# A change to a kernel

A Trainium2 kernel in raw Bass. Each change is traced through the code before it is run; then its result is given, and at the end why.

## The inputs

From the reference program:

~~~python
D_MODEL = 1024
BATCH = 1
SEQ = 128
DEPTH = 2
DEC_BATCH = 1
DEC_SEQ = 256
PAST_LEN = 128
GRID_W = 64
HEAD_DIM = 64
NA_HEADS = 4
NA_WIDTH = NA_HEADS * HEAD_DIM
NA_WIN_ROWS = 8
NA_WIN_COLS = 16
NA_QBLK_COLS = 16
NA_KBLK_COLS = NA_QBLK_COLS + NA_WIN_COLS
SC_WIDTH = 256
DA_HEADS = 4
DA_DIM = 64
DA_QK_WIDTH = 2 * DA_HEADS * DA_DIM
DA_V_WIDTH = DA_HEADS * 2 * DA_DIM
MIX_WIDTH = NA_WIDTH + SC_WIDTH + DA_V_WIDTH
IN_WIDTH = 3 * NA_WIDTH + 3 * SC_WIDTH + 2 * DA_QK_WIDTH + DA_V_WIDTH
IN_SPLITS = (NA_WIDTH, 2 * NA_WIDTH, 3 * NA_WIDTH,
             3 * NA_WIDTH + SC_WIDTH, 3 * NA_WIDTH + 2 * SC_WIDTH, 3 * NA_WIDTH + 3 * SC_WIDTH,
             3 * NA_WIDTH + 3 * SC_WIDTH + DA_QK_WIDTH, 3 * NA_WIDTH + 3 * SC_WIDTH + 2 * DA_QK_WIDTH)
QBLK = 128
ROPE_BASE = 10000.0
N_EXPERTS = 16
N_EXPERT_GROUPS = 4
EXPERTS_PER_GROUP = N_EXPERTS // N_EXPERT_GROUPS
TOP_K = 2
D_EXPERT = 256
DEEPNORM_ALPHA = (2 * DEPTH) ** 0.25
LN_EPS = 1e-5
def setup_inputs(seed: int = 0) -> dict:
    key = jax.random.key(seed)
    def nrm(i, shape, std):
        return jax.random.normal(jax.random.fold_in(key, i), shape, jnp.float32) * std
    D = D_MODEL
    return {
        "x_prompt": nrm(0, (BATCH, SEQ, D), 1.0),
        "x_sample": nrm(1, (DEC_BATCH, DEC_SEQ, D), 1.0),
        "cache_na_k": nrm(2, (DEC_BATCH, DEPTH, PAST_LEN, NA_HEADS, HEAD_DIM), 1.0),
        "cache_na_v": nrm(3, (DEC_BATCH, DEPTH, PAST_LEN, NA_HEADS, HEAD_DIM), 1.0),
        "cache_da_k": nrm(4, (DEC_BATCH, DEPTH, PAST_LEN, 2 * DA_HEADS, DA_DIM), 1.0),
        "cache_da_v": nrm(5, (DEC_BATCH, DEPTH, PAST_LEN, DA_HEADS, 2 * DA_DIM), 1.0),
        "c": nrm(6, (DEC_BATCH, D), 1.0),
        "c_ctx": nrm(7, (D,), 1.0),
        "w_mod": nrm(8, (DEPTH, D, 6 * D), 0.5 * D ** -0.5),
        "b_mod": nrm(9, (DEPTH, 6 * D), 0.02),
        "w_in": nrm(10, (DEPTH, D, IN_WIDTH), D ** -0.5),
        "na_rel_bias": nrm(11, (DEPTH, NA_HEADS, 2 * NA_WIN_ROWS - 1, 2 * NA_WIN_COLS - 1), 0.1),
        "sc_conv_w": nrm(12, (DEPTH, 3, SC_WIDTH), 3 ** -0.5),
        "sc_conv_b": nrm(13, (DEPTH, SC_WIDTH), 0.02),
        "da_lambda": nrm(14, (DEPTH, 4, DA_DIM), 0.1),
        "da_norm_g": 1.0 + nrm(15, (DEPTH, 2 * DA_DIM), 0.02),
        "w_out": nrm(16, (DEPTH, MIX_WIDTH, D), DEEPNORM_BETA * MIX_WIDTH ** -0.5),
        "ln1_g": 1.0 + nrm(17, (DEPTH, D), 0.02),
        "ln1_b": nrm(18, (DEPTH, D), 0.02),
        "w_router": nrm(19, (D, N_EXPERTS), D ** -0.5),
        "b_router": nrm(20, (N_EXPERTS,), 0.01),
        "moe_w1": nrm(21, (DEPTH, N_EXPERTS, D, D_EXPERT), D ** -0.5),
        "moe_w3": nrm(22, (DEPTH, N_EXPERTS, D, D_EXPERT), D ** -0.5),
        "moe_w2": nrm(23, (DEPTH, N_EXPERTS, D_EXPERT, D), DEEPNORM_BETA * D_EXPERT ** -0.5),
        "ln2_g": 1.0 + nrm(24, (DEPTH, D), 0.02),
        "ln2_b": nrm(25, (DEPTH, D), 0.02),
    }
def setup_inputs(seed=0):
    import zlib
    import numpy as np
    out = dict(_drawn_inputs(seed))
    spreads = {}
    factors = {'cache_na_k': 7.546,
     'cache_na_v': 6.631,
     'na_rel_bias': 64.0,
     'sc_conv_b': 30.94,
     'da_lambda': 4.216,
     'da_norm_g': 28.77,
     'b_router': 2.704}
    for name, (base, spread) in spreads.items():
        noise = np.random.default_rng([zlib.crc32(name.encode()), seed]).standard_normal(out[name].shape)
        drawn = base * np.exp(spread * noise) if base else spread * noise
        out[name] = __import__('jax').numpy.asarray(drawn.astype(out[name].dtype))
    for name, factor in factors.items():
        out[name] = (out[name] * factor).astype(out[name].dtype)
    return out
~~~

## The kernel

This version passes the check below. Parts that the changes do not touch are left out, as marked.

~~~python
from contextlib import ExitStack
import numpy as np
import concourse.bass as bass
from concourse import mybir
ALU = mybir.AluOpType
ACT = mybir.ActivationFunctionType
AX = mybir.AxisListType
F32 = mybir.dt.float32
BF16 = mybir.dt.bfloat16
U32 = mybir.dt.uint32
P = 128
D = 1024
KC = D // P
DEPTH = 2
TILES = 3
T = TILES * P
LAT = 2 * P
GRID_W = 64
DA_HEADS = 4
NA_HEADS = 4
DH = 64
E = 16
# ... lines 23 to 30 left out
SCALE = DH ** -0.5
# ... lines 32 to 40 left out
COLS = BLOCKS + 1
# ... lines 42 to 45 left out
VALUES = 3
# ... lines 47 to 55 left out
SLOT_BANK = {"A": 0, "B": 2, "C": 4, "D": 6, "E": 7}
STEPS = [("da", h, t) for h in range(DA_HEADS) for t in range(TILES)] + \
        [("na", h, t) for h in range(NA_HEADS) for t in range(TILES)]
N_STEPS = len(STEPS)
MIX_DELAY = 4
# ... lines 61 to 69 stand in the diff
            order.append(("rope", n - 1))
    return order
def projected(n):
    return (n % VALUES, n // VALUES) if n < KEY0 else (VALUES + (n - KEY0) // 2, (n - KEY0) % 2)
# ... lines 74 to 79 stand in the diff
    jobs += [(("score", 0), "A"), (("score", 1), "B")]
    mixes = 0
    for i, (kind, h, t) in enumerate(STEPS):
        if i + 2 < N_STEPS:
            jobs.append((("score", i + 2), "ABC"[(i + 2) % 3]))
        jobs.append((("probT", i), "D"))
        if i > 0:
            last, g, u = STEPS[i - 1]
            if u == 0:
                jobs.append((("out", last, g), "E"))
            if last == "da" and u == 2:
                jobs.append((("mod", 2 + g), "D"))
        if mixes < DA_HEADS and i == 3 * mixes + 2 + MIX_DELAY:
            jobs.append((("mixT", mixes), "D"))
# ... lines 94 to 100 stand in the diff
    for name, slot in jobs:
        assert name not in plan, name
        plan[name] = (slot, turn[slot])
        turn[slot] += 1
    return plan, turn
def hybrid_step_kernel(nc, walls, experts_in, x_in, cond_in, cache_in, bias_in, conv_in, lam_in, lamc_in, gain_in,
                       ln_in, router_in, brouter_in, bmod_in, bmod1_in, const_in,
                       y_prompt, y_sample, new_na_k, new_na_v, new_da_k, new_da_v):
    plan, turns = psum_plan()
# ... lines 110 to 112 left out
    with ExitStack() as ctx:
        def sb(name, shape, dt=F32):
            return ctx.enter_context(nc.sbuf_tensor(name, shape, dt))
        def sem(name):
            return ctx.enter_context(nc.semaphore(name))
# ... lines 118 to 128 left out
        bias = attn[:, 0:1536].rearrange("p (h s c) -> p h s c", h=NA_HEADS, s=6)
        probs = attn[:, 1536:3840].rearrange("p (b m k) -> p b m k", b=3, m=2)
        probT = attn[:, 3840:4608].rearrange("p (b k t) -> p b k t", b=2, k=3)
        mod2_b = attn[:, 0:4096].rearrange("p (c v d) -> p c v d", c=2, v=2)
        gate_b = sb("gate_b", [P, 2, D])
        ln_b = sb("ln_b", [P, 2, D])
        wide = sb("wide", [P, 1280])
        mrow = sb("mrow", [P, 4, 256])
        bmod1 = sb("bmod1", [P, DEPTH, 2, KC])
        modT = sb("modT", [P, 2, 2, KC])
# ... lines 139 to 161 left out
        stats = sb("stats", [P, 6, 2, 6])
        mv = sb("mv", [P, 6, 2])
        lnv = sb("lnv", [P, 6, 3])
        half = sb("half", [P, 4])
# ... lines 166 to 177 left out
        psum = ctx.enter_context(nc.psum_tensor("psum", [P, 8, 512], F32))
# ... lines 179 to 183 left out
        xn = act_a
        h2 = shared[:, 0:3072].rearrange("p (t d) -> p t d", t=TILES)
        mix = tail[:, 0:TILES * D].rearrange("p (c t) -> p c t", c=8)
        hT = act_b.rearrange("p (k t) -> p k t", k=KC)
# ... lines 188 to 198 left out
        full = {s: sem(f"full_{s}") for s in SLOT_BANK}
        free = {s: sem(f"free_{s}") for s in SLOT_BANK}
# ... lines 201 to 204 left out
        ln_in_s = sem("ln_in")
# ... lines 206 to 219 stand in the diff
        max_ready, prob_ready, av_done = sem("max_ready"), sem("prob_ready"), sem("av_done")
        ms_ready, rms_ready, on_ready, mix_sc = sem("ms_ready"), sem("rms_ready"), sem("on_ready"), sem("mix_sc")
        y_half = sem("y_half")
        h2_ready, h2_stored = sem("h2_ready"), sem("h2_stored")
# ... lines 224 to 238 left out
        def bank(name, n=1):
            b = SLOT_BANK[plan[name][0]]
            return psum[:, b:b + n, :] if n > 1 else psum[:, b, :]
        def claim(eng, L, name):
            slot, turn = plan[name]
            eng.wait_ge(free[slot], L * turns[slot] + turn + 1)
        def produced(ins, name):
            ins.then_inc(full[plan[name][0]], 1)
        def await_product(eng, L, name):
            slot, turn = plan[name]
            eng.wait_ge(full[slot], L * turns[slot] + turn + 1)
        def read_out(ins, name):
            ins.then_inc(free[plan[name][0]], 1)
        def await_read(eng, L, name):
            slot, turn = plan[name]
            eng.wait_ge(free[slot], L * turns[slot] + turn + 2)
        def before_last(L):
            return L.with_bounds(min_val=0, max_val=DEPTH - 2)
        def chain(eng, done):
            at = [0]
            def restart():
                at[0] = 0
                eng.sem_clear(done)
            def link(ins):
                at[0] += 1
                ins.then_inc(done, 1)
# ... lines 265 to 271 stand in the diff
        def stop_here(eng, name):
            eng.sem_inc(passed[name], 1)
        block = ctx.enter_context(nc.Block())
        @block.sync
        def _(sp):
# ... lines 277 to 280 left out
            sp.dma_start(bmod1[:, :, :, :], bmod1_in).then_inc(const_in_s, 16)
# ... lines 282 to 287 left out
            with sp.Fori(0, DEPTH) as L:
# ... lines 289 to 324 left out
                for m in range(1, PAIRS):
# ... lines 326 to 339 left out
                    with sp.Else():
                        if m > 1:
                            sp.wait_ge(pair_done, L * STAGES + (m + 1))
                        for q in buffers:
                            sp.sem_inc(up_in[q], 16)
                            sp.sem_inc(down_in[q], 16)
        @block.tensor
        def _(pe):
# ... lines 348 to 355 left out
            def mod_vector(L, v):
                claim(pe, L, ("mod", v))
                column_groups(bank(("mod", v))[:, 0:256], range(4), lambda g: item(L, MODS0 + 4 * (v - 2) + g))
                pe.drain().then_inc(full[plan[("mod", v)][0]], 1)
# ... lines 360 to 372 left out
            def first_mods_T(layer):
                pe.wait_ge(mod1_rows, layer + 1)
                for v in range(2):
                    for c in range(2):
                        ins = pe.transpose(ps_mod1T[:, v, c, :], mrow1[:, v, c * P:(c + 1) * P], ident)
                ins.then_inc(mod1T_full, 1)
# ... lines 379 to 381 left out
            def project(L, n, w):
# ... lines 383 to 386 left out
                if n < KEY0 and n % VALUES == 0:
                    await_read(pe, L, ("hT", part))
# ... lines 389 to 401 left out
            def rope(L, c):
                await_read(pe, L, ("proj", KEY0 + c))
                claim(pe, L, ("rope", c))
                src = kT[:, c, :] if c < 4 else qT[:, c - 4, :]
                ins = pe.matmul(bank(("rope", c))[:, 0:LAT], swap, src[:, P:P + LAT], start=True, stop=True)
                produced(ins, ("rope", c))
            def score(L, i):
                kind, h, t = STEPS[i]
# ... lines 410 to 432 left out
            def prob_transposes(L, i):
                kind, h, t = STEPS[i]
# ... lines 435 to 437 left out
            def attend(L, i):
                kind, h, t = STEPS[i]
# ... lines 440 to 458 left out
                if t == 2:
                    pe.drain().then_inc(full[plan[name][0]], 1)
            def out_proj(L, t):
# ... lines 462 to 478 left out
                if t == 2:
                    pe.drain().then_inc(full[plan[name][0]], 1)
                else:
                    produced(ins, name)
            def router_T(L, t):
                pe.wait_ge(h2_ready, 3 * L + t + 1)
                claim(pe, L, ("h2T", t))
                transposes(("h2T", t), KC, lambda k: h2[:, t, :].rearrange("p (a k) -> p a k", k=KC)[:, :, k])
            def router(L, t):
                await_read(pe, L, ("h2T", t))
# ... lines 489 to 560 left out
            for s in SLOT_BANK:
                pe.sem_inc(free[s], 1)
            for s in (pair_done, xT_full, up_full, hidT_full, down_full):
                pe.sem_inc(s, 1)
# ... lines 565 to 568 left out
            with pe.Fori(0, DEPTH) as L:
                w = {}
                for kind, n in projection_order():
                    if kind == "hT":
                        pe.wait_ge(pre_xn, 3 * L + n + 1)
                        claim(pe, L, (kind, n))
# ... lines 575 to 581 stand in the diff
                transposes("cacheT", 6, lambda c: cache[:, c * P:(c + 1) * P])
                for n in range(KEY0 + 9, KEY0 + 12):
                    await_read(pe, L, ("proj", n))
                claim(pe, L, "kout")
# ... lines 586 to 589 left out
                for i, (kind, h, t) in enumerate(STEPS):
# ... lines 591 to 597 left out
                    if mixes < DA_HEADS and i == 3 * mixes + 2 + MIX_DELAY:
                        pe.wait_ge(on_ready, 4 * L + mixes + 1)
                        claim(pe, L, ("mixT", mixes))
                        transposes(("mixT", mixes), 3, lambda k: on[:, k, :])
                        mixes += 1
                attend(L, N_STEPS - 1)
# ... lines 604 to 624 stand in the diff
                place = bank("place")
                for t in range(TILES):
                    for s in range(t + 1):
                        pe.matmul(place[:, t * E:(t + 1) * E], ones if s < t else utri, maskb[:, s * E:(s + 1) * E],
                                  start=(s == 0), stop=(s == t), skip_group_check=True)
                for t in range(TILES):
# ... lines 631 to 636 stand in the diff
                    ins = pe.matmul(bank("index")[:, 0:2 * COLS], sel[:, n, :],
                                    where[:, n, :, :].rearrange("p a b -> p (a b)"),
                                    start=(n == 0), stop=(n == 2 * TILES - 1))
                produced(ins, "index")
# ... lines 641 to 656 left out
        def _(act):
            restart, link = chain(act, act_done)
            copy = ACT.Copy
            def pre_normalise(layer, t):
# ... lines 661 to 680 stand in the diff
                piece, piece_half = PIECES[item]
                await_product(act, L, name)
                if piece in V_COL:
                    col = V_COL[piece] + 256 * piece_half
                    ins = act.activation(v_sb[:, part, col:col + 256], bank(name)[:, 0:256], copy)
                elif piece in KCH:
                    ins = act.activation(kT[:, KCH[piece] + 2 * piece_half + part, 0:T], bank(name)[:, 0:T], copy)
                else:
                    ins = act.activation(qT[:, QCH[piece] + 2 * piece_half + part, :], bank(name)[:, 0:T], copy,
                                         scale=SCALE if piece in ("daq", "naq") else 1.0)
# ... lines 691 to 693 left out
            act.activation(conds[:, 0, :, :], condv[:, :, :], ACT.Exp, scale=-1.0).then_inc(cond_exp, 1)
            for s in (xT_ready, up_exp, hidT_ready):
                act.sem_inc(s, 1)
            act.sem_inc(yo_ready, 2)
            act.sem_inc(yo_stored, 32)
# ... lines 699 to 712 stand in the diff
                act.activation(lams[:, 2:4], lams[:, 0:2], ACT.Exp).then_inc(lam_exp, 1)
                await_product(act, L, "cacheT")
                read_out(act.activation(kT[:, :, 384:512], bank("cacheT", 2).rearrange("p a b -> p (a b)")[:, 0:768]
                                        .rearrange("p (c t) -> p c t", c=6), copy), "cacheT")
                await_product(act, L, "kout")
# ... lines 718 to 723 left out
                def exps(i):
                    kind, h, t = STEPS[i]
                    nk = P if t == 0 else 384
                    act.wait_ge(max_ready, N_STEPS * L + i + 1)
                    if i >= 3:
                        await_product(act, L, ("probT", i - 3))
                    n = 2 if kind == "da" else 1
                    for m in range(n):
                        src = bank(("score", i), 2)[:, m, 0:nk]
# ... lines 733 to 735 left out
                def probT_out(i):
                    kind, h, t = STEPS[i]
                    n = 1 if t == 0 else 3
                    name = ("probT", i)
                    await_product(act, L, name)
# ... lines 741 to 744 left out
                def head_out(i):
                    kind, h, t = STEPS[i]
                    name = ("out", kind, h)
                    await_product(act, L, name)
# ... lines 749 to 760 left out
                def mod_store(h):
                    act.wait_ge(mrow_ready, 4 * L + h + 1)
                    for c in range(2):
                        act.dma_start(mod_d[c, h, :].rearrange("(g n) -> g n", g=4),
                                      mrow[c:c + 97:32, h, :]).then_inc(mod_stored, 16)
                exps(0)
                mixes = 0
                for i in range(N_STEPS):
# ... lines 769 to 775 left out
                    if mixes < DA_HEADS and i == 3 * mixes + 2 + MIX_DELAY:
                        name = ("mixT", mixes)
                        await_product(act, L, name)
# ... lines 779 to 781 left out
                def h2T_out(t):
                    name = ("h2T", t)
                    await_product(act, L, name)
                    read_out(act.activation(hT[:, :, t * P:(t + 1) * P],
                                            bank(name, 2).rearrange("p a (b q) -> p (a b) q", q=P), copy), name)
                    act.wait_ge(h2_ready, 3 * L + t + 1)
                    act.dma_start(h2_d[t * P:(t + 1) * P, :], h2[:, t, :]).then_inc(h2_stored, 16)
                def logit_exps(t):
# ... lines 790 to 806 stand in the diff
                h2T_out(2)
# ... lines 808 to 816 left out
                def up_exps(i):
                    act.wait_ge(up_full, i + 1)
                    act.wait_ge(hid_ready, i)
                    act.activation(silu, psD[:, 0:DE], ACT.Exp, scale=-1.0).then_inc(up_exp, 1)
# ... lines 821 to 824 left out
                def block_out(after, j):
# ... lines 826 to 829 left out
                    act.dma_start(moe_d[bass.ds(j * P, P), :], yo).then_inc(yo_stored, 16)
# ... lines 831 to 841 left out
                act.wait_ge(gates_ready, L + 1)
# ... lines 843 to 857 stand in the diff
            act.wait_ge(x_out, 48)
            act.wait_ge(state_out, 64 * DEPTH + 16)
        @block.vector
        def _(dve):
            restart, link = chain(dve, dve_done)
            tt, ts, stt = dve.tensor_tensor, dve.tensor_scalar, dve.scalar_tensor_tensor
            def norm_stats(L, n, src):
                for half_n in range(2):
                    ins = dve.bn_stats(stats[:, n % 3, half_n, :], src[:, 512 * half_n:512 * half_n + 512])
                    link(ins)
                dve.bn_aggr(mv[:, n % 3, :], stats[:, n % 3, :, :].rearrange("p a b -> p (a b)")).then_inc(stats_ready, 1)
            def pre_stats(t):
                for half_n in range(2):
                    ins = dve.bn_stats(stats[:, 3 + t, half_n, :], x[:, t, 512 * half_n:512 * half_n + 512])
                    link(ins)
                dve.bn_aggr(mv[:, 3 + t, :], stats[:, 3 + t, :, :].rearrange("p a b -> p (a b)")).then_inc(pre_mv, 1)
            def mod_out(L, v):
                name = ("mod", v)
# ... lines 876 to 882 stand in the diff
            link(dve.memset(tab[:, T_NONE:T_NONE + 1], 0.0))
            dve.sem_inc(hid_ready, 1)
            dve.sem_inc(gained, 1)
            dve.sem_inc(silu_step, 3)
            link(dve.memset(condT[:, :, :], 0.0))
            link(dve.memset(half[:, 0:3], -0.5))
            dve.memset(half[:, 3:4], EPS).then_inc(cond_ready, 1)
            dve.wait_ge(cond_in_s, 16)
            dve.wait_ge(cond_exp, 1)
            link(ts(conds[:, 1, :, :], conds[:, 0, :, :], 1.0, None, ALU.add))
            link(dve.reciprocal(conds[:, 0, :, :], conds[:, 1, :, :]))
            tt(condT[:, :, 0:2], condv[:, :, :].rearrange("p c k -> p k c"),
               conds[:, 0, :, :].rearrange("p c k -> p k c"), ALU.mult).then_inc(cond_ready, 1)
            dve.wait_ge(x_in_s[0], 16)
            pre_stats(0)
            def first_mods_rows(layer):
                dve.wait_ge(mod1_full, layer + 1)
                dve.tensor_copy(mrow1[:, :, :], ps_mod1).then_inc(mod1_rows, 1)
            def first_mods_out(layer, b):
                dve.wait_ge(mod1T_full, layer + 1)
                for c in range(2):
                    for v in range(2):
                        ins = tt(modT[:, c, v, :].rearrange("p (g h) -> p g h", h=2),
                                 ps_mod1T[:, v, :, c::32].rearrange("p h g -> p g h"),
                                 b[:, v, :].rearrange("p (g h) -> p g h", h=2), ALU.add)
                ins.then_inc(mod1_biased, 1)
                dve.wait_ge(mod1_biased, layer + 1)
                ts(modT[:, :, 1, :], modT[:, :, 1, :], 1.0, None, ALU.add).then_inc(mod1_ready, 1)
            first_mods_rows(0)
            dve.wait_ge(const_in_s, 32)
            first_mods_out(0, bmod1[:, 0, :, :])
            for t in (1, 2):
                dve.wait_ge(x_in_s[t], 16)
                pre_stats(t)
            dve.wait_ge(router_in_s, 48)
            dve.tensor_copy(constb[:, 0:P], wide[:, 0:P]).then_inc(constb_ready, 1)
            dve.memset(constb[:, P:2 * P], 1.0).then_inc(constb_ready, 1)
            dve.tensor_copy(constb[:, 2 * P:3 * P], wide[:, P:2 * P]).then_inc(constb_ready, 1)
# ... lines 921 to 937 stand in the diff
                    dve.tensor_reduce(lams[:, a:a + 1], wide[:, 64 * a:64 * a + 64], AX.X, ALU.add).then_inc(lam_dot, 1)
                dve.wait_ge(lam_dot, 2 * L + 2)
                for c in range(8):
                    name = ("rope", c)
                    await_product(dve, L, name)
                    src = (kT[:, c, :] if c < 4 else qT[:, c - 4, :])[:, P:P + LAT]
# ... lines 944 to 946 left out
                    tt(src, src, wide[:, 0:LAT], ALU.add).then_inc(roped, 1)
# ... lines 948 to 952 left out
                def row_max(i):
                    kind, h, t = STEPS[i]
                    nk = P if t == 0 else 384
                    name = ("score", i)
                    await_product(dve, L, name)
# ... lines 958 to 968 left out
                def probabilities(i):
                    kind, h, t = STEPS[i]
# ... lines 971 to 974 left out
                    if kind == "da":
# ... lines 976 to 978 left out
                        stt(p[:, 0, :], p[:, 0, :], r[:, 0:1], p[:, 1, :], ALU.mult, ALU.subtract).then_inc(prob_ready, 1)
                    else:
                        link(dve.reciprocal(r[:, 0:1], rsum[:, i % 3, 0:1]))
                        ts(p[:, 0, :], p[:, 0, :], r[:, 0:1], None, ALU.mult).then_inc(prob_ready, 1)
                def head_scale(h):
                    dve.wait_ge(rms_ready, 4 * L + h + 1)
                    if h:
                        await_product(dve, L, ("mixT", h - 1))
# ... lines 987 to 989 left out
                    dve.sem_inc(on_ready, 1)
                def conv(c):
# ... lines 992 to 998 left out
                    dve.sem_inc(mix_sc, 1)
# ... lines 1000 to 1011 left out
                def residual(t, tmp):
# ... lines 1013 to 1021 stand in the diff
                    await_product(dve, L, name)
                    ins = tt(wide[:, 0:D], bank(name, 2).rearrange("p a b -> p (a b)"), gate_b[:, min(t, 1), :], ALU.mult)
                    read_out(ins, name)
# ... lines 1025 to 1027 left out
                def last_residual(half_n):
# ... lines 1029 to 1031 left out
                    else:
                        await_product(dve, L, name)
# ... lines 1034 to 1037 left out
                    else:
                        read_out(ins, name)
                        await_read(dve, L, name)
                    link(stt(x[:, t, c], x[:, t, c], ALPHA, wide[:, c], ALU.mult, ALU.add))
                    link(dve.bn_stats(stats[:, (3 + 2 * t) % 3, half_n, :], x[:, t, c]))
                    if half_n == 1:
# ... lines 1044 to 1056 stand in the diff
                dve.wait_ge(mod2_in, 16 * (L + 1))
                modulate(0)
                first_residual(1)
                last_residual(0)
                first_gain(1)
# ... lines 1062 to 1071 stand in the diff
                    return rt[:, n, :].rearrange("p (g j) -> p g j", j=4)
                def ranks(val, n_out, a, b):
# ... lines 1074 to 1084 left out
                for t in range(TILES):
                    await_read(dve, L, ("logit", t))
# ... lines 1087 to 1091 left out
                link(ts(v16(4), v16(4), 2.0, None, ALU.is_lt))
                link(tt(v16(5), v16(4), v16(3), ALU.mult))
                link(dve.tensor_reduce(rt[:, 6, 0:TILES * GROUPS], v44(5), AX.X, ALU.add))
                ranks(rt[:, 6, 0:TILES * GROUPS], rt[:, 7, 0:TILES * GROUPS].rearrange("p (t g) -> p t g", g=4), 0, 1)
                link(ts(rt[:, 7, 0:TILES * GROUPS], rt[:, 7, 0:TILES * GROUPS], 1.0, None, ALU.is_lt))
# ... lines 1097 to 1102 stand in the diff
                link(tt(v16(9).rearrange("p (t e) -> p t e", t=TILES), v16(9).rearrange("p (t e) -> p t e", t=TILES),
                        st[:, 3:6].rearrange("p (t u) -> p t u", u=1).broadcast_to([P, TILES, E]), ALU.mult))
                await_product(dve, L, "place")
                tokens = rt[:, 2, 0:E]
                read_out(dve.tensor_copy(rt[:, :, :].rearrange("p n e -> p (n e)")[:, TILES * E:(2 * TILES + 1) * E],
# ... lines 1108 to 1130 left out
                dve.sem_inc(who_ready, 1)
# ... lines 1132 to 1172 left out
                dve.sem_inc(sel_ready, 1)
# ... lines 1174 to 1181 left out
                dve.sem_inc(table_ready, 1)
                await_product(dve, L, "index")
                src = bank("index")[:, 0:2 * COLS]
# ... lines 1185 to 1190 left out
                dve.sem_inc(gates_ready, 1)
                first = dve.value_load(tabu[0:1, T_FIRST:T_FIRST + 1], min_val=1, max_val=BLOCKS * DEPTH + 1)
                count = dve.value_load(tabu[0:1, T_COUNT:T_COUNT + 1], min_val=1, max_val=BLOCKS)
                with dve.Fori(0, count) as j:
                    i = j + first
                    dve.wait_ge(up_exp, i + 1)
                    ts(silu, silu, 1.0, None, ALU.add).then_inc(silu_step, 1)
# ... lines 1198 to 1204 left out
                def combine(t):
                    a, b = fetched[2 * t], fetched[2 * t + 1]
                    dve.wait_ge(first_gated, 3 * L + t + 1)
                    dve.wait_ge(pick_in[2 * t + 1], 16 * (L + 1))
                    link(stt(a, b, gates[:, 1, t:t + 1], a, ALU.mult, ALU.add))
                    link(tt(a, a, gate_b[:, min(t, 1), :], ALU.mult))
                    residual(t, a)
# ... lines 1212 to 1226 stand in the diff
            def rstd(L, n):
                pool.wait_ge(stats_ready, 9 * L + n - 2)
                reciprocal_root(n % 3, rstd_ready)
            def pre_rstd_of(layer, t):
                pool.wait_ge(pre_mv, 3 * layer + t + 1)
# ... lines 1232 to 1238 stand in the diff
                pool.dma_start(cache[:, :], cache_in[l]).then_inc(layer_in_s, 16)
                pool.dma_start(convp[:, :, :], conv_in[l]).then_inc(layer_in_s, 16)
                pool.dma_start(lamv[:, :, :], lam_in[l].partition_broadcast(P)).then_inc(layer_in_s, 16)
                pool.dma_start(lamc[:, :], lamc_in[l].partition_broadcast(P)).then_inc(layer_in_s, 16)
                pool.dma_start(gain[:, :], gain_in[l].partition_broadcast(P)).then_inc(layer_in_s, 16)
                for g in range(4):
                    pool.dma_start(mrow[32 * g:32 * g + 32, :, :], bmod_in[l, g].partition_broadcast(32)).then_inc(bmod_in_s, 16)
# ... lines 1246 to 1250 left out
            pool.dma_start(bias[:, :, :, :], bias_in[0]).then_inc(layer_bias_in, 16)
            pool.sem_inc(gcol_ready, 1)
            with pool.Fori(0, DEPTH) as L:
                restart()
                pool.wait_ge(gained, 6 * L + 1)
                stop_here(pool, "pool")
                pool.dma_start(ln_b[:, :, :], ln_in[L, 0:2].partition_broadcast(P)).then_inc(ln_in_s, 16)
# ... lines 1258 to 1261 left out
                with pool.If(L < 1):
                    pool.wait_ge(ln_in_s, 16)
                    pool.wait_ge(roped, 8)
                    for q in range(4):
                        pool.dma_start(moe_d.rearrange("(b p) d -> p b d", p=P)[:, BLOCKS // 4 * q:BLOCKS // 4 * (q + 1), :],
                                       ln_b[:, 0:1, :].broadcast_to([P, BLOCKS // 4, D])).then_inc(filled, 16)
                    pool.wait_ge(filled, 64)
                for h in range(DA_HEADS):
# ... lines 1270 to 1272 left out
                    pool.tensor_tensor(msr[:, 2, :], msr[:, 1, :], half[:, 0:3], ALU.pow).then_inc(rms_ready, 1)
# ... lines 1274 to 1278 left out
                pool.dma_start(mod2_b[:, :, :, :], mod_d[:, 1:3, :].partition_broadcast(P)).then_inc(mod2_in, 16)
                for n in range(3, 9):
                    rstd(L, n)
                pool.wait_ge(h2_ready, 3 * L + 3)
                stop_here(pool, "pool")
                pool.dma_start(ln_b[:, :, :], ln_in[L, 2:4].partition_broadcast(P)).then_inc(ln_in_s, 16)
                pool.dma_start(gate_b[:, :, :], mod_d[:, 3, :].partition_broadcast(P)).then_inc(gate2_in, 16)
                pool.wait_ge(h2_stored, 16 * 3 * (L + 1))
                await_read(pool, L, "index")
# ... lines 1288 to 1291 left out
                with pool.Fori(0, count + 1) as j:
                    i = j + first + L
                    pool.wait_ge(xT_full, i)
                    pool.tensor_copy(gcol[:, :], gidx[:, bass.ds(j, 1)]).then_inc(gcol_ready, 1)
                    pool.wait_ge(gcol_ready, i + 1)
                    stop_here(pool, "pool")
                    pool.indirect_dma_start(xg, None, h2_d[:, :],
                                            bass.IndirectOffsetOnAxis(gcol[:, 0:1], 0)).then_inc(xg_in, 16)
# ... lines 1300 to 1306 left out
                for t in range(TILES):
                    for a in range(2):
# ... lines 1309 to 1324 stand in the diff
                    pool.dma_start(bias[:, :, :, :], bias_in[before_last(L) + 1]).then_inc(layer_bias_in, 16)
# ... lines 1326 to 1370 left out
        for n, (piece, half) in enumerate(PIECES):
# ... lines 1372 to 1393 left out
    ins = {
        "weights": _weights(a(w_mod), a(w_in), a(w_out)),
        "experts": _experts(a(moe_w1), a(moe_w3), a(moe_w2)),
        "x": np.concatenate([a(x_prompt)[0], a(x_sample)[0]]).reshape(TILES, P, D),
        "cond": np.stack([a(c_ctx), a(c)[0]]).reshape(2, P, KC).transpose(1, 0, 2),
        "cache": cache,
# ... lines 1400 to 1411 left out
    ins = {k: np.ascontiguousarray(v) for k, v in ins.items()}
# ... lines 1413 to 1422 left out
~~~

## The check

Each version is built for the chip and then run in the instruction-level simulator with its race detector on. The run must end, and the outputs must be finite and agree with the reference within bounds. A version can fail by a data race, a semaphore race, a deadlock, NaN or inf, wrong values, a read of memory that it has not written, or a refusal by the build. The simulator fills memory that was never written with NaN and refuses most reads of bytes that still belong to an earlier tile.

## Change 1, to the kernel above

~~~diff
--- before.py
+++ after.py
@@ -61,9 +61,13 @@
 def projection_order():
     order = []
     for n in range(KEY0):
-        if n < TILES:
-            order.append(("hT", n))
+        if n == 0:
+            order.append(("hT", 0))
         order.append(("proj", n))
+        if n % VALUES == 0 and n // VALUES < TILES - 1:
+            order.append(("xn", n // VALUES + 1))
+        if n % VALUES == 1 and n // VALUES < TILES - 1:
+            order.append(("hT", n // VALUES + 1))
     for n in range(2 * (len(PIECES) - VALUES)):
         order.append(("proj", KEY0 + n))
         if 0 < n <= ROPES:
@@ -74,6 +78,8 @@
 def psum_plan():
     jobs, at = [], 0
     for name in projection_order():
+        if name[0] == "xn":
+            continue
         jobs.append((name, "DE"[name[1] % 2] if name[0] == "rope" else "BCA"[at % 3]))
         at += name[0] != "rope"
     jobs += [("cacheT", "C"), ("kout", "B")]
@@ -94,7 +100,7 @@
             mixes += 1
     jobs += [(("y", t), "ABC"[t]) for t in range(TILES)]
     for t in range(TILES):
-        jobs += [(("h2T", t), "ABC"[t]), (("logit", t), "DED"[t])]
+        jobs += [(("h2T", t), "ABC"[t]), (("logit", t), "E")]
     jobs.append(("place", "E"))
     jobs.append(("index", "D"))
     turn, plan = {s: 0 for s in SLOT_BANK}, {}
@@ -206,14 +212,13 @@
         cond_exp, cond_ready = sem("cond_exp"), sem("cond_ready")
         constb_ready = sem("constb_ready")
         lam_dot, lam_exp = sem("lam_dot"), sem("lam_exp")
-        stats_ready, rstd_ready, xn_ready = sem("stats_ready"), sem("rstd_ready"), sem("xn_ready")
+        stats_ready, rstd_ready = sem("stats_ready"), sem("rstd_ready")
         pre_mv, pre_rstd, pre_xn = sem("pre_mv"), sem("pre_rstd"), sem("pre_xn")
         gained = sem("gained")
         mrow_ready, mod_stored = sem("mrow_ready"), sem("mod_stored")
         mod1_full, mod1_rows, mod1T_full, mod1_biased, mod1_ready = (
             sem(n) for n in ("mod1_full", "mod1_rows", "mod1T_full", "mod1_biased", "mod1_ready"))
         gate1_in, mod2_in, gate2_in = sem("gate1_in"), sem("mod2_in"), sem("gate2_in")
-        hT_second = sem("hT_second")
         roped = sem("roped")
         kout_ready, state_out = sem("kout_ready"), sem("state_out")
         bias_ready = sem("bias_ready")
@@ -265,7 +270,7 @@
                 eng.wait_ge(done, at[0])
             return restart, link
         ps_mod1 = psum[:, 6, :].rearrange("p (v n) -> p v n", v=2)
-        ps_mod1T = psum[:, 7, :].rearrange("p (v c r) -> p v c r", v=2, c=2)
+        ps_mod1T = psum[:, 6, :].rearrange("p (v c r) -> p v c r", v=2, c=2)
         psA, psB, psC, psD = (psum[:, 0:2, :].rearrange("p a b -> p (a b)"), psum[:, 2, :],
                               psum[:, 4:6, :].rearrange("p a b -> p (a b)"), psum[:, 6, :])
         passed = {e: sem(f"passed_{e}") for e in ("sp", "pe", "act", "pool")}
@@ -575,7 +580,7 @@
                         transposes((kind, n), KC, lambda k: xn[:, n, :].rearrange("p (a k) -> p a k", k=KC)[:, :, k])
                     elif kind == "rope":
                         rope(L, n)
-                    else:
+                    elif kind == "proj":
                         project(L, n, w)
                 pe.wait_ge(layer_in_s, (L + 1) * 16 * 5)
                 claim(pe, L, "cacheT")
@@ -604,21 +609,17 @@
                 for t in range(TILES):
                     out_proj(L, t)
                 with pe.If(L < DEPTH - 1):
-                    claim(pe, L, ("logit", 0))
+                    claim(pe, L, "index")
                     first_mods(lambda j: item(L, NEXT0 + j), (range(4),))
                 router_T(L, 0)
                 router_T(L, 1)
-                with pe.If(L < DEPTH - 1):
-                    claim(pe, L, ("logit", 1))
-                    first_mods_T(L + 1)
                 pe.wait_ge(router_in_s, 48)
                 router(L, 0)
-                with pe.If(L < DEPTH - 1):
-                    pe.wait_ge(mod1_ready, L + 2)
-                    stop_here(pe, "pe")
                 router(L, 1)
                 router_T(L, 2)
                 router(L, 2)
+                with pe.If(L < DEPTH - 1):
+                    first_mods_T(L + 1)
                 pe.wait_ge(constb_ready, 3)
                 pe.wait_ge(mask_ready, L + 1)
                 claim(pe, L, "place")
@@ -631,6 +632,9 @@
                     ins = pe.matmul(place[:, TILES * E:TILES * E + E], ones, maskb[:, t * E:(t + 1) * E],
                                     start=(t == 0), stop=(t == TILES - 1), skip_group_check=True)
                 produced(ins, "place")
+                with pe.If(L < DEPTH - 1):
+                    pe.wait_ge(mod1_ready, L + 2)
+                    stop_here(pe, "pe")
                 pe.wait_ge(sel_ready, L + 1)
                 claim(pe, L, "index")
                 for n in range(2 * TILES):
@@ -661,20 +665,16 @@
                 act.wait_ge(pre_rstd, 3 * layer + t + 1)
                 act.activation(xn[:, t, :], x[:, t, :], ACT.Identity, scale=lnv[:, 3 + t, 1:2],
                                bias=lnv[:, 3 + t, 2:3]).then_inc(pre_xn, 1)
-            def normalise(L, n, src, dst):
-                act.wait_ge(rstd_ready, 9 * L + n - 2)
-                act.activation(dst, src, ACT.Identity, scale=lnv[:, n % 3, 1:2],
-                               bias=lnv[:, n % 3, 2:3]).then_inc(xn_ready, 1)
-            def modulated(t, first_k):
+            def modulated(t):
                 src, c = bank(("hT", t), 2).rearrange("p a b -> p (a b)"), min(t, 1)
-                for k in range(first_k, KC):
+                for k in range(KC):
                     ins = act.activation(hT[:, k, t * P:(t + 1) * P], src[:, k * P:(k + 1) * P],
                                          ACT.Identity, scale=modT[:, c, 1, k:k + 1], bias=modT[:, c, 0, k:k + 1])
                 return ins
             def modulate_first(layer):
                 act.wait_ge(mod1_ready, layer + 1)
                 await_product(act, layer, ("hT", 0))
-                read_out(modulated(0, 0), ("hT", 0))
+                read_out(modulated(0), ("hT", 0))
             def project_out(L, n):
                 name = ("proj", n)
                 item, part = projected(n)
@@ -699,14 +699,14 @@
             act.sem_inc(state_out, 16)
             pre_normalise(0, 0)
             modulate_first(0)
-            pre_normalise(0, 1)
-            pre_normalise(0, 2)
             with act.Fori(0, DEPTH) as L:
                 restart()
                 for kind, n in projection_order():
                     if kind == "hT" and n > 0:
                         await_product(act, L, (kind, n))
-                        modulated(n, KC // 2).then_inc(hT_second, 1)
+                        read_out(modulated(n), (kind, n))
+                    elif kind == "xn":
+                        pre_normalise(L, n)
                     elif kind == "proj":
                         project_out(L, n)
                 act.wait_ge(lam_dot, 2 * L + 2)
@@ -790,17 +790,7 @@
                     name = ("logit", t)
                     await_product(act, L, name)
                     read_out(act.activation(rt[:, 0, t * E:(t + 1) * E], bank(name)[:, 0:E], ACT.Exp, scale=-1.0), name)
-                def post_norm(t):
-                    normalise(L, 3 + 2 * t, x[:, t, :], x[:, t, :])
-                def pre_norm(t):
-                    normalise(L, 4 + 2 * t, x[:, t, :], h2[:, t, :])
-                post_norm(0)
-                pre_norm(0)
-                post_norm(1)
-                pre_norm(1)
-                post_norm(2)
                 h2T_out(0)
-                pre_norm(2)
                 h2T_out(1)
                 logit_exps(0)
                 logit_exps(1)
@@ -843,15 +833,9 @@
                 for t in range(TILES):
                     act.wait_ge(pick_in[2 * t], 16 * (L + 1))
                     act.activation(fetched[2 * t], fetched[2 * t], copy, scale=gates[:, 0, t:t + 1]).then_inc(first_gated, 1)
-                normalise(L, 9, x[:, 0, :], x[:, 0, :])
-                normalise(L, 10, x[:, 1, :], x[:, 1, :])
                 with act.If(L < DEPTH - 1):
                     pre_normalise(L + 1, 0)
                     modulate_first(L + 1)
-                normalise(L, 11, x[:, 2, :], x[:, 2, :])
-                with act.If(L < DEPTH - 1):
-                    for t in (1, 2):
-                        pre_normalise(L + 1, t)
             for t in range(TILES):
                 act.wait_ge(gained, 6 * (DEPTH - 1) + 3 + t + 2)
                 act.dma_start(y_prompt if t == 0 else y_sample[(t - 1) * P:t * P, :], x[:, t, :]).then_inc(x_out, 16)
@@ -876,7 +860,10 @@
                 if v == 2:
                     dve.wait_ge(bmod_in_s, 64 * (L + 1))
                 await_product(dve, L, name)
-                link(tt(mrow[:, v - 2, :], bank(name)[:, 0:256], mrow[:, v - 2, :], ALU.add))
+                if v == 4:
+                    link(stt(mrow[:, v - 2, :], bank(name)[:, 0:256], 1.0, mrow[:, v - 2, :], ALU.add, ALU.add))
+                else:
+                    link(tt(mrow[:, v - 2, :], bank(name)[:, 0:256], mrow[:, v - 2, :], ALU.add))
                 dve.sem_inc(free[plan[name][0]], 1)
                 dve.sem_inc(mrow_ready, 1)
             link(dve.memset(tab[:, :], 1.0))
@@ -921,17 +908,6 @@
             dve.wait_ge(constb_ready, 3)
             with dve.Fori(0, DEPTH) as L:
                 restart()
-                dve.wait_ge(mod1_ready, L + 1)
-                for t in (1, 2):
-                    name = ("hT", t)
-                    await_product(dve, L, name)
-                    c = min(t, 1)
-                    for k in range(KC // 2):
-                        ins = ts(hT[:, k, t * P:(t + 1) * P], bank(name, 2).rearrange("p a b -> p (a b)")[:, k * P:(k + 1) * P],
-                                 modT[:, c, 1, k:k + 1], modT[:, c, 0, k:k + 1], ALU.mult, ALU.add)
-                    link(ins)
-                    dve.wait_ge(hT_second, 2 * L + t)
-                    dve.sem_inc(free[plan[name][0]], 1)
                 dve.wait_ge(layer_in_s, (L + 1) * 16 * 5)
                 link(tt(wide[:, 0:128].rearrange("p (a b) -> p a b", a=2), lamv[:, 0:3:2, :], lamv[:, 1:4:2, :], ALU.mult))
                 for a in range(2):
@@ -1013,9 +989,15 @@
                     ins = stt(x[:, t, :], x[:, t, :], ALPHA, tmp, ALU.mult, ALU.add)
                     link(ins)
                 dve.wait_ge(gate1_in, 16 * (L + 1))
-                def gain_bias(t):
-                    link(tt(x[:, t, :], x[:, t, :], ln_b[:, 0, :], ALU.mult))
-                    link(tt(x[:, t, :], x[:, t, :], ln_b[:, 1, :], ALU.add))
+                def centred(t, n, to, by):
+                    dve.wait_ge(stats_ready, 9 * L + n - 2)
+                    link(stt(to, x[:, t, :], mv[:, n % 3, 0:1], by, ALU.subtract, ALU.mult))
+                def scaled(L, n, to, plus):
+                    dve.wait_ge(rstd_ready, 9 * L + n - 2)
+                    return stt(to, to, lnv[:, n % 3, 1:2], plus, ALU.mult, ALU.add)
+                def gain_bias(t, n):
+                    centred(t, n, x[:, t, :], ln_b[:, 0, :])
+                    link(scaled(L, n, x[:, t, :], ln_b[:, 1, :]))
                     dve.sem_inc(gained, 1)
                 def first_residual(t):
                     name = ("y", t)
@@ -1044,13 +1026,11 @@
                         dve.bn_aggr(mv[:, (3 + 2 * t) % 3, :], stats[:, (3 + 2 * t) % 3, :, :].rearrange("p a b -> p (a b)"))\
                             .then_inc(stats_ready, 1)
                 def first_gain(t):
-                    dve.wait_ge(xn_ready, 9 * L + 1 + 2 * t)
-                    gain_bias(t)
+                    gain_bias(t, 3 + 2 * t)
                     norm_stats(L, 4 + 2 * t, x[:, t, :])
                 def modulate(t):
-                    dve.wait_ge(xn_ready, 9 * L + 2 + 2 * t)
-                    link(stt(h2[:, t, :], mod2_b[:, min(t, 1), 1, :], 1.0, h2[:, t, :], ALU.add, ALU.mult))
-                    tt(h2[:, t, :], h2[:, t, :], mod2_b[:, min(t, 1), 0, :], ALU.add).then_inc(h2_ready, 1)
+                    centred(t, 4 + 2 * t, h2[:, t, :], mod2_b[:, min(t, 1), 1, :])
+                    scaled(L, 4 + 2 * t, h2[:, t, :], mod2_b[:, min(t, 1), 0, :]).then_inc(h2_ready, 1)
                 dve.wait_ge(ln_in_s, (2 * L + 1) * 16)
                 first_residual(0)
                 first_gain(0)
@@ -1062,10 +1042,9 @@
                 last_residual(1)
                 modulate(1)
                 first_gain(2)
+                modulate(2)
                 with dve.If(L < DEPTH - 1):
                     first_mods_rows(L + 1)
-                    first_mods_out(L + 1, bmod1[:, bass.ds(before_last(L) + 1, 1), :, :].rearrange("p u v k -> p (u v) k"))
-                modulate(2)
                 def v16(n):
                     return rt[:, n, :]
                 def v44(n):
@@ -1097,6 +1076,8 @@
                 link(tt(v44(8), v44(4), rt[:, 7, 0:TILES * GROUPS].rearrange("p (g u) -> p g u", u=1)
                         .broadcast_to([P, TILES * GROUPS, 4]), ALU.mult))
                 dve.tensor_copy(maskb[:, :], v16(8)).then_inc(mask_ready, 1)
+                with dve.If(L < DEPTH - 1):
+                    first_mods_out(L + 1, bmod1[:, bass.ds(before_last(L) + 1, 1), :, :].rearrange("p u v k -> p (u v) k"))
                 link(tt(v16(9), v16(8), v16(2), ALU.mult))
                 link(dve.tensor_reduce(st[:, 0:3], v16(9).rearrange("p (t e) -> p t e", t=TILES), AX.X, ALU.add))
                 link(dve.reciprocal(st[:, 3:6], st[:, 0:3]))
@@ -1212,15 +1193,11 @@
                     norm_stats(L, 9 + t, x[:, t, :])
                 dve.wait_ge(gate2_in, 16 * (L + 1))
                 dve.wait_ge(ln_in_s, (2 * L + 2) * 16)
-                combine(0)
-                combine(1)
-                dve.wait_ge(gained, 6 * L + 5)
-                pre_stats(0)
-                combine(2)
-                for t in (1, 2):
-                    dve.wait_ge(xn_ready, 9 * L + 7 + t)
-                    gain_bias(t)
-                    pre_stats(t)
+                for t in range(TILES):
+                    combine(t)
+                    gain_bias(t, 9 + t)
+                    with dve.If(L < DEPTH - 1):
+                        pre_stats(t)
         @block.gpsimd
         def _(pool):
             restart, link = chain(pool, pool_done)
@@ -1232,7 +1209,11 @@
                 reciprocal_root(3 + t, pre_rstd)
             def reciprocal_root(b, done):
                 link(pool.tensor_tensor(lnv[:, b, 0:1], mv[:, b, 1:2], half[:, 3:4], ALU.add))
-                link(pool.tensor_tensor(lnv[:, b, 1:2], lnv[:, b, 0:1], half[:, 0:1], ALU.pow))
+                root = pool.tensor_tensor(lnv[:, b, 1:2], lnv[:, b, 0:1], half[:, 0:1], ALU.pow)
+                if done is rstd_ready:
+                    root.then_inc(done, 1)
+                    return
+                link(root)
                 pool.tensor_scalar(lnv[:, b, 2:3], mv[:, b, 0:1], lnv[:, b, 1:2], -1.0, ALU.mult, ALU.mult)\
                     .then_inc(done, 1)
             def layer_loads(l):
@@ -1309,16 +1290,10 @@
                         pool.indirect_dma_start(fetched[2 * t + a], None, moe_d[:, :],
                                                 bass.IndirectOffsetOnAxis(ridx[:, a, t:t + 1], 0))\
                             .then_inc(pick_in[2 * t + a], 16)
-                pool.wait_ge(ln_in_s, (2 * L + 2) * 16)
-                rstd(L, 9)
-                pool.wait_ge(xn_ready, 9 * L + 7)
-                link(pool.tensor_tensor(x[:, 0, :], x[:, 0, :], ln_b[:, 0, :], ALU.mult))
-                pool.tensor_tensor(x[:, 0, :], x[:, 0, :], ln_b[:, 1, :], ALU.add).then_inc(gained, 1)
-                rstd(L, 10)
-                pre_rstd_of(L + 1, 0)
-                rstd(L, 11)
-                for t in (1, 2):
-                    pre_rstd_of(L + 1, t)
+                for t in range(TILES):
+                    rstd(L, 9 + t)
+                    with pool.If(L < DEPTH - 1):
+                        pre_rstd_of(L + 1, t)
                 with pool.If(L < DEPTH - 1):
                     pool.wait_ge(pair_done, (L + 1) * STAGES + 1)
                     stop_here(pool, "pool")
~~~

### Trace

1. Hunks in order.
 - `projection_order`: emits `("xn", 1|2)` and moves `("hT", 1|2)` between projections.
 - `psum_plan`: skips "xn"; all three logits are now in slot E (bank 7).
 - Semaphores `xn_ready` and `hT_second` are dropped.
 - `ps_mod1T` moves from bank 7 to bank 6.
 - PE: "xn" falls through; `claim(pe, L, "index")` precedes `first_mods`; `first_mods_T` comes after `router(L, 2)`; the `mod1_ready` wait comes after `place`.
 - ACT: `normalise` removed, `modulated` covers all chunks, `pre_normalise` for t=1,2 moves into the layer.
 - DVE: `mod_out` adds 1.0 for v=4; the hT half is removed; `centred`/`scaled` replace the ACT normalise; `first_mods_rows` and `first_mods_out` are moved; the last loop puts `pre_stats(t)` under `dve.If(L < DEPTH - 1)`.
 - Pool: `reciprocal_root` ends early for `rstd_ready`; the x[:, 0] gain is removed; `pre_rstd_of(L + 1, t)` goes under `pool.If(L < DEPTH - 1)`.

2. Projection order. With three values and three tiles the list begins hT0, proj0, xn1, proj1, hT1, proj2, proj3, xn2, proj4, hT2, proj5, proj6. `project` awaits the read of hT part at n=0, 3, 6, and hT1 and hT2 are issued before n=3 and n=6. Could PE and ACT wait on each other? PE's hT1 needs `pre_xn` 3L+2. ACT issues that after `project_out(L, 0)`, which needs only proj0. Both engines walk one list, so no cycle appears. In layer 0 the `pre_xn` increments are t=0 before the loop and t=1, 2 inside it, giving 3.

3. Does hT still get its one read increment per use? Previously DVE did `dve.sem_inc(free[...])` for tiles 1 and 2; now ACT does `read_out(modulated(n), (kind, n))`. It is one increment each, carried by the last activation. The modT reads follow the `mod1_ready` wait that ACT made in `modulate_first`. This count balances.

4. Bank 6 holding both mod results. PE `first_mods` writes bank 6, DVE copies it to `mrow1` and raises `mod1_rows`, and only then does `first_mods_T` write bank 6 (2*2*128 = 512 fp32, one bank). DVE reads it after `mod1T_full`, and PE waits `mod1_ready` L+2 before the index matmuls. Before `first_mods`, `claim(pe, L, "index")` requires every earlier D job to be read, and no logit is in D any more. `place` is in bank 7, so DVE's read of bank 6 does not meet it. Ordered.

5. Logits all in E. PE runs router_T0, router_T1, router0, router1, router_T2, router2. router1's claim needs logit 0 read; ACT does h2T_out(0), h2T_out(1), logit_exps(0), logit_exps(1). Before router_T2, DVE must have finished `modulate(2)`, which now precedes `first_mods_rows`. `first_mods_T` needs `mod1_rows` from the latter, which waits only `mod1_full` from `first_mods`. Then `mask_ready` precedes `first_mods_out`, whose input comes from `first_mods_T`, already issued ahead of PE's `mask_ready` wait. No cycle.

6. The new normalisation. `stt(to, x, mean, by, subtract, mult)` and then `stt(to, to, rstd, plus, mult, add)` gives (x-mean)*gain*rstd + bias. For h2 the factor is scale row v=4, index v-2=2, which is `mod2_b[:, c, 1, :]` from `mod_d[:, 1:3]`, now already 1+scale. All streams are SBUF and the scalars are [P,1]. `centred` waits `stats_ready` 9L+n-2, `scaled` waits `rstd_ready` 9L+n-2. Could lnv slot n%3 be overwritten too soon? n=7 statistics come in `last_residual(1)`, after `modulate(0)` has used n=4; likewise n=6 follows n=3. The values are as before.

7. `gained`: 1 initially, plus three first gains and three last gains per layer, six in all. The final ACT wait for t=0 is 6+3+0+2 = 11, equal to 1+6+3+1. It matches.

8. The conditional statistics. `link` reads `at[0] += 1`, `ins.then_inc(done, 1)`, `eng.wait_ge(done, at[0])`. The count `at[0]` is a Python number fixed as the code is emitted; `restart` resets it and clears `done` only at the head of each layer. `pre_stats` calls `link(ins)` twice. Is any `link` left unexecuted on some path? `with dve.If(L < DEPTH - 1): pre_stats(t)` is emitted for t=0, 1, 2 inside the runtime loop `dve.Fori(0, DEPTH)`, so the emitted waits after it already count the two links inside.

9. Numbers. Let `at[0]` be K after `gain_bias(0, 9)`. The guarded `pre_stats(0)` takes K+1 and K+2. The first link of `combine(1)` waits for K+3. Layer L=0: the condition 0 < 1 holds, `dve_done` goes K, K+1, K+2, K+3, and the wait passes. Layer L=1: 1 < 1 is false, so the two bn_stats do not execute. `dve_done` stands at K, the stt of `combine(1)` raises it to K+1, and DVE waits for K+3. Nothing else raises `dve_done` before that wait ends: increments come from this chain on DVE itself, held at the wait. The removed lines called `pre_stats` outside any If, and the other conditional blocks on DVE (`first_mods_rows`, `first_mods_out`) use direct semaphores, not `link`. The printed Else on sync makes up skipped increments; the two new Ifs have none.

10. Pool shows the same thing. Per t, `rstd(L, 9 + t)` links once, and the guarded `pre_rstd_of` links twice through `reciprocal_root` (its `done` is `pre_rstd`, so the early return is not taken). In L=1, with M after rstd 9, the link in rstd 10 waits for M+3 while `pool_done` reaches M+1. `rstd_ready` for n=10 then never arrives either.

11. Consequence. In layer 1 DVE stops in `combine(1)`, so `gained` stops at 11. ACT's final wait for t=1 needs 12, and the run cannot end.

12. Aliases of `act_a` and `shared` are in lines left out, so nothing about later writes of xn or h2 is concluded. The riskiest other access, bank 6, closed in step 4. Of what is met, the missing chain increments are certain on every schedule once layer 1 reaches its last loop. The forecast is a hang there.

Verdict before the run: it deadlocks (chance of passing: 4 in 100).

### Result

The version deadlocked.

~~~text
DeadlockException: Deadlock detected!
simulate(): machine quiescent with 12 timeline(s) still parked — deadlock:
  Core 0: DVE waits for an instruction of its own.
  The program has branches, so an instruction said to be still to come may never run.
  Core 0: DVE is stuck at I-4255 (TensorTensor, kernel.py:1191): dve_done (Sem119) is 190 and must be >= 192. DVE I-3418 (TensorTensor, kernel.py:912) adds 1 on each pass of its loop, and DVE is stuck in that loop at I-4255; 208 more instructions would add to it.
  Core 0: SP is stuck at I-4665 (EventSemaphore): barrier_Pool_Activation_PE_DVE_SP_release (Sem97) is 0 and must be >= 1. PL I-4668 (EventSemaphore) would add 4, but comes 27 instructions after I-4603, where PL is stuck.
  Core 0: ACT is stuck at I-3346 (DMACopy, kernel.py:841): gained (Sem142) is 1
~~~

## Trying a fix

Steps 9 and 10 found this: `dve_done` at 190 against 192 is K+1 against K+3, with K = 189. The `gained` line is cut after "1". The skipped branches must supply two counts on `dve_done` and `pool_done`; an Else keeps the last layer's statistics skipped.

~~~diff
--- before.py
+++ after.py
@@ -1199,4 +1199,6 @@
                     with dve.If(L < DEPTH - 1):
                         pre_stats(t)
+                    with dve.Else():
+                        dve.sem_inc(dve_done, 2)
         @block.gpsimd
         def _(pool):
@@ -1295,4 +1297,6 @@
                     with pool.If(L < DEPTH - 1):
                         pre_rstd_of(L + 1, t)
+                    with pool.Else():
+                        pool.sem_inc(pool_done, 2)
                 with pool.If(L < DEPTH - 1):
                     pool.wait_ge(pair_done, (L + 1) * STAGES + 1)
~~~

Each Else adds the two counts of the skipped links, so both paths leave the chain at the emitted number. Every earlier link has been waited for, and the next link's increment follows the addition on the same engine, so no early pass arises. In layer 1 nothing reads the skipped statistics. The risk is a second fault behind the hang, in the final values or a race; layer 0 ran through the same code, which weighs for passing. Chance of passing: 83 in 100.

The patched version passed the check.

The run confirms that two counts on each skipped branch let layer 1 finish; the patched version was not run on a chip. It cures the fault: every wait keeps its meaning, and in layer 0 the chain is unchanged. It gives up nothing of the change. The Pool hunk was not run alone; by the code, Pool's next `link` would fall two short without it. "layer 0 ran through the same code" leaves out both Else branches, which layer 0 never enters.

## Why change 1 failed

The rule is that of `link`: its wait takes a Python count fixed when the code is emitted, so every path through a runtime branch has to add to the engine's `done` semaphore, before the next `link`, as many as the emitted code counted over all arms of the branch. `restart` evens the count only at the head of a layer. Before the change `pre_stats` and `pre_rstd_of` ran in every layer, the last included, so emitted and executed counts agreed. A chip would hang too by the code, since the semaphore never reaches the count (not run).

The trace in hindsight. The first forecast, a hang in layer 1, was right. Step 8 found the count kept in Python across a runtime branch, and step 9 the layer that skips it. Step 9 also has the place right: the stt of `combine(1)` adds its one, and the wait that its link emits holds back the next instruction. The TensorTensor in the message is likely the `gate_b` multiply behind that wait. Step 10's Pool fault is real in the code, but its "`pool_done` reaches M+1" does not happen in the failing run: `rstd(L, 10)` first waits for `stats_ready`, which DVE, stopped in `combine(1)`, does not raise, so Pool stops before that link. Step 12 left the aliases open; the run of the patched version raised no complaint on them.

To carry over. When an instruction moves under a runtime If, check whether a build-time counter numbers its semaphore increment: later waits, up to the counter's next restart, still count it on the path that skips it.
